# A change to a kernel

A Trainium2 kernel in raw Bass. Each change is traced through the code before it is run; then its result is given, and at the end why.

## The inputs

From the reference program:

~~~python
D_MODEL = 1024
BATCH = 1
SEQ = 1024
DEPTH = 1
GLA_HEADS = 4
GLA_DK = D_MODEL // 16
GLA_DV = D_MODEL // 8
GLA_RANK = 16
GLA_GATE_NORM = 16.0
ML_HEADS = 4
ML_DK = D_MODEL // 16
ML_DV = D_MODEL // 8
ML_CONV = 4
S5_GROUP = 16
S5_WIDTH = D_MODEL // 2
S5_GROUPS = S5_WIDTH // S5_GROUP
S5_STATE = 64
S5_DT_MIN = 0.001
S5_DT_MAX = 0.1
CHUNK = 64
FFN_HIDDEN = ((8 * D_MODEL + 767) // 768) * 256
N_BRANCH = 3
RMS_EPS = 1e-6
IN_SIZES = (
    GLA_HEADS * GLA_DK,
    GLA_HEADS * GLA_DK,
    GLA_HEADS * GLA_DV,
    GLA_RANK,
    GLA_HEADS * GLA_DV,
    ML_HEADS * ML_DK,
    ML_HEADS * ML_DK,
    ML_HEADS * ML_DV,
    ML_HEADS,
    ML_HEADS,
    ML_HEADS * ML_DV,
    S5_WIDTH,
    N_BRANCH * D_MODEL,
)
IN_DIM = sum(IN_SIZES)
DEPTH_2 = 2
MEM_LEN = 256
HEAD_DIM = 64
N_MIX_HEADS = D_MODEL // HEAD_DIM
N_MEM_HEADS = 4
N_TOK_HEADS = N_MIX_HEADS - N_MEM_HEADS
TOK_WIDTH = N_TOK_HEADS * HEAD_DIM
MEM_WIDTH = N_MEM_HEADS * HEAD_DIM
Q_LORA = 384
def setup_inputs(seed=0):
    out = dict(first_inputs(seed))
    for name, value in second_inputs(seed + 1).items():
        if name != "x":
            out[name + "_2"] = value
    return out
def setup_inputs(seed=0):
    import zlib
    import numpy as np
    out = dict(_drawn_inputs(seed))
    spreads = {}
    factors = {'ml_conv_b': 6.677,
     'ml_i_b': 7.322,
     's5_lam_re': 200.0,
     's5_glu_b': 8.0,
     'branch_gate_b': 8.0,
     'mla_q_norm_2': 8.0,
     'mla_kv_norm_2': 8.0,
     'lru_conv_b_2': 20.096,
     'lru_b_rgate_2': 64.0,
     'lru_b_igate_2': 56.961,
     'ln_g_2': 40.268,
     'ln_b_2': 21.52}
    for name, (base, spread) in spreads.items():
        noise = np.random.default_rng([zlib.crc32(name.encode()), seed]).standard_normal(out[name].shape)
        drawn = base * np.exp(spread * noise) if base else spread * noise
        out[name] = jnp.asarray(drawn.astype(out[name].dtype))
    for name, factor in factors.items():
        out[name] = (out[name] * factor).astype(out[name].dtype)
    return out
~~~

## The kernel

This version passes the check below. Parts that the changes do not touch are left out, as marked.

~~~python
import math
from contextlib import ExitStack
import numpy as np
import concourse.bass as bass
from concourse import mybir
F32 = mybir.dt.float32
F32R = mybir.dt.float32r
I32 = mybir.dt.int32
BF16 = mybir.dt.bfloat16
ACT = mybir.ActivationFunctionType
ALU = mybir.AluOpType
AX = mybir.AxisListType
P = 128
D = 1024
T = 1024
DT = D // P
HALF = 512
CH = T // P
# ... lines 19 to 29 left out
FT = FFN // P
TOK_HEADS = 12
MEM_HEADS = 4
MEM = 256
QK = 96
# ... lines 35 to 41 left out
    at = 0
# ... lines 43 to 54 left out
    at = 0
# ... lines 56 to 62 left out
    def __init__(self, sem, n=0):
        self.sem, self.n = sem, n
    def at(self, k):
        return self.sem, self.n + k
# ... lines 67 to 83 left out
    def __init__(self, sp=None, pe=None, act=None, dve=None, pool=None):
        self.sp, self.pe, self.act, self.dve, self.pool = sp, pe, act, dve, pool
# ... lines 86 to 92 left out
        at = next(first[2], None)
# ... lines 94 to 102 left out
def build(nc, a):
    ctx = ExitStack()
    with ctx:
        names = {}
        spans = []
        def sb_in(scope, name, shape, dt=F32, high=False):
            names[name] = names.get(name, 0) + 1
            name = f"{name}_sb{names[name]}"
            size = -(-int(np.prod(shape[1:])) * 4 // 32) * 32
            edges = sorted(spans)
            holes = list(zip([SBUF_LO] + [e for _, e in edges], [b for b, _ in edges] + [SBUF_HI]))
            fits = [(lo, hi) for lo, hi in holes if hi - lo >= size]
            assert fits, (name, size, holes)
            at = (fits[-1][1] - size) // 32 * 32 if high else fits[0][0]
            span = (at, at + size)
            spans.append(span)
            scope.callback(spans.remove, span)
            return nc.alloc_sbuf_tensor_at(name, shape, dt, offset=at)
        def sb_over(name, shape, dt, at):
            return nc.alloc_sbuf_tensor_at(name, shape, dt, offset=at)
# ... lines 123 to 128 left out
        def split_in(scope, name, n, cols=T, high=False):
# ... lines 130 to 133 left out
        def sem_again(name):
            return spare.pop(0) if spare else sem(name)
        def over(counts):
            for count, times in counts:
                spare.append(Count(count.sem, count.n + times))
        ps = ctx.enter_context(nc.psum_tensor("ps", [P, 8, HALF], F32))
        pair = [ps[:, 2 * p:2 * p + 2, :].rearrange("p a n -> p (a n)") for p in range(4)]
# ... lines 141 to 151 left out
        def C(name, lo=0, hi=None):
# ... lines 153 to 159 left out
        act_free = sem("act_free")
# ... lines 161 to 170 left out
        pe_s, pe_o, act_p, dve_o = sem("pe_s"), sem("pe_o"), sem("act_p"), sem("dve_o")
        free = {"act": act_free, "dve": dve_free}
# ... lines 173 to 204 left out
        def linear(nm, kt, rhs, plan, emit, own=None, ntok=T, split_to=None, aside=None,
                   aside_act=None):
            ktp = kt
            U = len(plan)
# ... lines 209 to 345 left out
        def token_major(chunks, cols, kt, lhs, dest, aside=None, aside_act=None):
# ... lines 347 to 350 left out
            with nc.Block() as block:
# ... lines 352 to 355 left out
                def _(pe):
                    for k in range(kt):
# ... lines 358 to 360 left out
                        lo = (k % per) * cols
# ... lines 362 to 472 left out
        def dense(at, nm, kt, rhs, plan, emit, banks, pace=1.0, store=None, jobs=None, needs=None, due=None,
                  keep=0):
# ... lines 475 to 583 left out
        def dense_tokens(at, lhs, dest, banks, pace=1.0, store=None):
# ... lines 585 to 597 left out
            def on_pe(pe):
                for c, (b, before, *_) in enumerate(jobs):
                    for k in range(DT):
# ... lines 601 to 606 left out
                        lo = k % 2 * HALF
# ... lines 608 to 651 left out
        def statistic(at, total, ready, banks, width, dg, st, root=True):
# ... lines 653 to 698 left out
        tokens = lambda h: slice(h * HALF, (h + 1) * HALF)
        LATE_HALVES = [(u, (0, 1)) for u in range(4)] + [(u, (h,)) for h in range(2) for u in range(4, 8)]
        EARLY_HALVES = [(u, (h,)) for h in range(2) for u in range(4)]
        def split_block(n, src, parts, mul=None, func=None):
# ... lines 703 to 779 left out
        with ExitStack() as scope:
# ... lines 781 to 794 left out
            K = lambda n: 15.0 + 3.2 * n
            N0 = S(ADA_EARLY) + 2.0
            def modulation():
# ... lines 798 to 816 left out
                def on_act(act, link):
# ... lines 818 to 822 left out
                    nc.scalar.activation(act0[:, 1:2], act0[:, 1:2], ACT.Copy).then_inc(act_free.sem, 8)
# ... lines 824 to 933 left out
            def memory_keys():
# ... lines 935 to 946 left out
                def on_pe(pe):
                    for layer in range(2):
# ... lines 949 to 960 left out
                        for part in range(2):
# ... lines 962 to 964 left out
                            for k in range(4 * part, 4 * part + 4):
                                lo = k % 4 * MEM
# ... lines 967 to 1104 left out
        def gate_to_memory(at, b, outbox, banks, pace, keep=0):
# ... lines 1106 to 1111 left out
        def merge_part(at, n, b, parts, scope, outbox, banks, pace=1.0, split_to=None, jobs=None, needs=None):
# ... lines 1113 to 1126 left out
            if split_to:
# ... lines 1128 to 1130 left out
                def round_sum(act, link):
                    for m in range(8):
                        yield at + (m + 1) * job + 2.6
                        act.wait_ge(free["dve"].sem, part.freed[m])
# ... lines 1135 to 1145 left out
            def fetch(sp):
                for m in range(8):
                    yield at + (m - 2) * (part.end - at) / 8 + 2.0 if m >= 2 else at - 12.0 + m
                    if m >= 2:
                        if split_to:
                            sp.wait_ge(lo_s.sem, m - 1)
                        else:
                            sp.wait_ge(free["dve"].sem, part.freed[m - 2])
# ... lines 1154 to 1168 left out
        with ExitStack() as s2:
# ... lines 1170 to 1196 left out
            def scores():
                def on_pe(pe):
                    for c4 in quads:
                        yield Z0 - 12.0 + 6.0 * c4
                        pe.wait_ge(free["act"].sem, q_in)
                        pe.wait_ge(free["dve"].sem, k_in)
# ... lines 1203 to 1216 left out
                    pe.wait_ge(free["act"].sem, small_in)
# ... lines 1218 to 1341 left out
            def rows(sp):
                yield heads_in.end + 3.0
                sp.wait_ge(free["act"].sem, small_in)
# ... lines 1345 to 1354 left out
        with ExitStack() as s2:
# ... lines 1356 to 1360 left out
            keys = grown[:].rearrange("p (c a d) -> p c a d", c=CH, a=2)
# ... lines 1362 to 1366 left out
            turned_s, keys_t, keys_s, state_t, state_s = (sem("gla_turned"), sem("gla_keys_turned"), sem("gla_keys"),
# ... lines 1368 to 1374 left out
            v_in = [(free[e].sem, free[e].n) for e in ("act", "dve")]
            S0 = values.end + 2.0
            def outputs():
                def on_pe(pe):
# ... lines 1379 to 1390 left out
                    pe.wait_ge(keys_s.sem, 4)
# ... lines 1392 to 1433 left out
                def on_act(act, link):
# ... lines 1435 to 1440 left out
                    for c in range(CH // 2):
# ... lines 1442 to 1444 left out
                        nc.scalar.activation(keys[:, 2 * c:2 * c + 2].rearrange("p c a d -> p (c a d)"), ps[:, c],
                                             ACT.Copy).then_inc(keys_s.sem, 1)
                    for h in range(HEADS):
                        yield S0 + 21.0 + 7.0 * h
                        act.wait_ge(y_t.sem, h + 1)
                        nc.scalar.activation(Y[:, h], pair[h % 2], ACT.Copy).then_inc(y_s.sem, 1)
# ... lines 1451 to 1519 left out
        with ExitStack() as s2:
# ... lines 1521 to 1532 left out
            def gating():
                def on_dve(dve, link):
                    for m in range(4):
                        yield gate.end * (m + 1) / 4 + 1.6
                        dve.wait_ge(free["act"].sem, b_gate + m + 1)
# ... lines 1538 to 1555 left out
            def convolution():
                times = [gate.end + (queries.end - gate.end) * (m + 1) / 4 for m in range(4)]
                def on_dve(dve, link):
                    for m, (out, box, before, _) in enumerate(conv_places):
                        yield times[m] + 1.6
                        dve.wait_ge(free["act"].sem, queries.freed[m])
# ... lines 1562 to 1905 left out
        with ExitStack() as scope:
# ... lines 1907 to 1922 left out
            pr = sb_in(scope, "ml_pr", [P, 2, T])
# ... lines 1924 to 1932 left out
            row_in, qk_in, v_in, og_in, units_s = (sem_again("ml_rows_loaded"), sem_again("ml_qk_loaded"),
# ... lines 1934 to 1949 left out
            U = lambda n: 44.0 + 10.5 * n
            INV = lambda t: U(4 * t + 3) + 13.0 - t
            def activation():
                def on_act(act, link):
                    for t in range(4):
                        yield 0.5 + 3.0 * t
                        nc.scalar.activation(by_block(Y[:, t]), by_step(u_[:, t]), ACT.Gelu_apprx_tanh).then_inc(gelu_s.sem, 1)
                        act.wait_ge(*gelu_s.at(t + 1))
                        nc.scalar.activation(YP[0][:, t], Y[:, t], ACT.Copy).then_inc(hi_s.sem, 1)
                def rest(eng, vec_eng, t, count):
                    eng.wait_ge(*hi_s.at(t + 1))
                    vec_eng.tensor_tensor(YP[1][:, t], Y[:, t], YP[0][:, t].bitcast(F32), ALU.subtract).then_inc(count.sem, 1)
                def on_dve(dve, link):
                    for t in (0, 2):
                        yield 3.6 + 3.0 * t
                        rest(dve, nc.vector, t, lo_dve)
                def on_pool(pool, link):
                    for t in (1, 3):
                        yield 3.6 + 3.0 * t
                        rest(pool, nc.gpsimd, t, lo_pool)
                return Part(None, None, on_act, on_dve, on_pool)
# ... lines 1971 to 1977 left out
            def gated():
                end = lambda u, h: glu.job_end[(u, (h,))]
                def on_dve(dve, link):
                    for h in range(2):
                        for u in range(4):
                            yield end(u, h) + 1.2
                            dve.wait_ge(free["act"].sem, glu.freed_half[(u, h)])
# ... lines 1985 to 2005 left out
            def memory():
                def on_sp(sp):
                    yield -20.0
                    for dst, row in ((G, 0), (lf, 1)):
                        sp.dma_start(dst[:], rows_out[row]).then_inc(row_in.sem, 16)
# ... lines 2011 to 2123 left out
                def on_act(act, link):
# ... lines 2125 to 2134 left out
                    for a_, bank in ((0, 2), (1, 0)):
                        yield 33.2 + 1.5 * a_
                        act.wait_ge(*alpha_t.at(a_ + 1))
                        nc.scalar.activation(qa[:, a_], pair[bank], ACT.Exp).then_inc(alpha_s.sem, 1)
# ... lines 2139 to 2171 left out
                def on_dve(dve, link):
# ... lines 2173 to 2176 left out
                    dve.wait_ge(*row_in.at(32))
# ... lines 2178 to 2300 left out
        with ExitStack() as scope:
# ... lines 2302 to 2429 left out
            def emit(e, link, m, cols, tile, src):
                if e == "act":
                    return nc.scalar.activation(hbox[:, m // 2, cols], src, ACT.Silu)
                link.eng.wait_ge(free["act"].sem, hidden.freed_half[(m - 1, cols.start // HALF)])
# ... lines 2434 to 2447 left out
        with ExitStack() as scope:
# ... lines 2449 to 2464 left out
            def emit(e, link, m, cols, tile, src):
# ... lines 2466 to 2469 left out
                link.eng.wait_ge(act_free.sem, b_act + m // 2 + 1)
# ... lines 2471 to 2536 left out
            def products():
# ... lines 2538 to 2545 left out
                def on_pe(pe):
                    for g in range(WINO):
                        banks = [4 * (g % 2) + b for b in range(4)]
                        for j in range(7):
                            yield G(g, j)
                            if j == 0:
                                if g == 1:
                                    pe.wait_ge(act_free.sem, first.freed[2])
# ... lines 2554 to 2701 left out
        with ExitStack() as scope:
# ... lines 2703 to 2719 left out
            steps = [(p, k) for p in range(4) for k in range(FT)]
# ... lines 2721 to 2728 left out
            def passes():
                def on_pe(pe):
                    for j, (p, k) in enumerate(steps):
# ... lines 2732 to 2735 left out
                        if k == 0 and p >= 2:
                            pe.wait_ge(act_free.sem, b_free + 4 * (p - 1))
# ... lines 2738 to 2747 left out
                def on_act(act, link):
                    def high():
# ... lines 2750 to 2763 left out
                    def results():
                        for p in range(4):
                            cols = tokens(p // 2)
                            for m in range(4):
# ... lines 2768 to 2774 left out
                                nc.scalar.activation(X2[:, n % 8, cols], ps[:, 4 * (p % 2) + m], ACT.Copy
                                                     ).then_inc(act_free.sem, 1)
                    return ordered(high(), weights(), results())
                def on_dve(dve, link):
                    def low():
                        for j in range(len(steps)):
                            yield max(j - RING + 1, 0) * STEP + 0.9
                            dve.wait_ge(*split_s.at(j + 1))
                            nc.vector.tensor_tensor(hs[1][:, j % RING], source(j), hs[0][:, j % RING].bitcast(F32),
                                                    ALU.subtract).then_inc(hid_s.sem, 1)
# ... lines 2785 to 2906 left out
        def attention(iters, U, dq, keys_n, scale, q_of, k_of, v_of, out_of, sfx, rounded, project=None, gating=None):
            causal = project is not None
# ... lines 2909 to 2934 left out
            after = {"act": [], "dve": []}
# ... lines 2936 to 2941 left out
            if causal:
                steps = [(u, t, s) for u in range(U) for t in range(2) for s in range(4 * t + 4)]
                last = lambda t: 4 * t + 3
            else:
                steps = [(u, t, s) for u in range(U) for t in range(2) for s in range(keys_n // P)]
# ... lines 2947 to 2949 left out
            base, b_s, b_o, b_p, b_do = pe_done.n, pe_s.n, pe_o.n, act_p.n, dve_o.n
            b_e = {"act": act_free.n, "dve": dve_free.n}
            s0 = stream["slot"]
            def val(i, per, value):
                if i is None:
                    return value
# ... lines 2956 to 2969 stand in the diff
                    else:
                        with eng.Fori(0, iters, 1) as i:
                            body(i)
                refilled = refill()
                assert not (causal and left)
                with nc.Block() as block:
# ... lines 2976 to 2982 left out
                    if causal:
                        @block.sync
                        def _(sp):
# ... lines 2986 to 2988 left out
                                sp.dma_start(raw_w[:, n % RAW], a["w"][n + RAW]).then_inc(w_full[n % RAW].sem, 16)
                            def to_row(u):
# ... lines 2991 to 3002 stand in the diff
                                if kind == "R":
# ... lines 3004 to 3013 stand in the diff
                                    pool.wait_ge(dve_o.sem, b_do + 2 * u)
                                    gating.product(pool, u // 2 - 1)
                                if kind == "S" and u == 0:
                                    gating.first(pool)
                                if kind == "S" and u == U - 1:
                                    gating.low(pool, U // 2 - 1)
                    @block.tensor
                    def _(pe):
                        def body(i):
                            reached = {"act": -1, "dve": -1}
                            def reads_of(e, value):
                                if value > reached[e]:
                                    reached[e] = value
                                    pe.wait_ge(free[e].sem, val(i, after[e][-1], value))
# ... lines 3028 to 3036 left out
                            def evacuated(e, job):
                                reads_of(e, b_e[e] + after[e][at[job]])
                            def weigh(n):
                                u, t, s = steps[n]
                                lo, hi = span(t, s)
                                g = 2 * u + t
# ... lines 3043 to 3049 stand in the diff
                                project.turn(pair_of(("V", u, 0)))
                            def maxima(u, b):
                                if causal and b == 0:
                                    evacuated("act", ("Q", u, 0))
                                    evacuated("dve", ("Q", u, 0))
                                o = pair_of(("A", u, b))
                                if causal:
# ... lines 3057 to 3064 stand in the diff
                                else:
                                    for j in range(4):
                                        mm = nc.tensor.matmul(
                                            o[:, j * MEM:(j + 1) * MEM],
                                            rounded(u)[0][:, (4 * b + j) * P:(4 * b + j + 1) * P],
                                            rounded(u)[1], start=True, stop=True)
# ... lines 3071 to 3075 left out
                            for kind, u in seq:
# ... lines 3077 to 3086 left out
                                elif kind == "R":
                                    evacuated("dve", ("A", u, 1))
                                    o = pair_of(("R", u, 0))
                                    for c in range(CH):
                                        mm = nc.tensor.matmul(o[dq:dq + 1, c * P:(c + 1) * P], mx[:, u % 2, c:c + 1],
                                                              ident, start=True, stop=True)
                                    mm.then_inc(pe_done.sem, 1)
                                if kind == "S":
# ... lines 3095 to 3100 stand in the diff
                                        _, t, s = steps[n]
                                        lo, hi = span(t, s)
# ... lines 3103 to 3111 stand in the diff
                                        mm.then_inc(pe_s.sem, 1)
                                        if causal and u + 1 < U and n - mine[0] == 1:
                                            turn_values(u + 1)
                                        if n > mine[0]:
                                            weigh(n - 1)
                                        if causal and u + 1 < U:
# ... lines 3118 to 3122 left out
                        looped(pe, body)
                    @block.scalar
                    def _(act):
# ... lines 3126 to 3131 stand in the diff
                            for kind, u in seq:
                                if kind == "V":
                                    take_part(i, "V", u)
                                if kind == "P":
# ... lines 3136 to 3142 stand in the diff
                                    else:
                                        put_off.append((u, j))
                                if kind == "S":
                                    for n, (u2, t, s) in enumerate(steps):
                                        if u2 != u:
# ... lines 3148 to 3156 stand in the diff
                                                               ).then_inc(act_free.sem, 1)
                                        if causal and u + 1 < U and n == step_at[(u, 0, 1)]:
                                            take_part(i, "V", u + 1)
                                        if causal and n == step_at[(u, 1, 0)] and put_off:
# ... lines 3161 to 3168 left out
                    def _(dve):
                        link = Link(dve, dve_own)
                        def take_maxima(i, u, b):
                            j = at[("A", u, b)]
                            dve.wait_ge(pe_done.sem, val(i, J, base + j + 1))
# ... lines 3174 to 3181 left out
                        def normalise(i, u, t):
                            mine = slice(64 * (u % 2), 64 * (u % 2) + 64)
                            other = slice(64 - 64 * (u % 2), 128 - 64 * (u % 2))
                            dve.wait_ge(pe_o.sem, val(i, len(steps), b_o + step_at[(u, t, last(t))] + 1))
                            link(nc.vector.reciprocal(rec[mine], ps[other, 6 + t]))
                            nc.vector.tensor_tensor(out_of(i, u)[:, HALF * t:HALF * (t + 1)], ps[mine, 6 + t],
                                                    rec[mine], ALU.mult).then_inc(dve_o.sem, 1)
                            dve.wait_ge(dve_o.sem, val(i, 2 * U, b_do + 2 * u + t + 1))
                        def body(i):
                            late = None
                            if i is not None:
                                link.loop(i, dve_links)
                            for kind, u in seq:
                                if kind == "P":
                                    j = at[("Q", u, 0)]
# ... lines 3197 to 3204 stand in the diff
                                    for b in range(CH if causal else 2):
                                        take_maxima(i, u, b)
                                if kind == "R":
                                    j = at[("R", u, 0)]
                                    dve.wait_ge(pe_done.sem, val(i, J, base + j + 1))
# ... lines 3210 to 3216 stand in the diff
                                                                ALU.mult).then_inc(dve_free.sem, 1)
                                if kind == "S":
                                    between = range(2) if causal and u + 1 < U else ()
# ... lines 3220 to 3234 left out
            act_free.n += after["act"][-1] * iters
            dve_free.n += after["dve"][-1] * iters
            pe_s.n += len(steps) * iters
            pe_o.n += len(steps) * iters
            act_p.n += len(steps) * iters
# ... lines 3240 to 3246 stand in the diff
                vm = sb_in(scope, "mem_v", [P, MEM // P, MEM_HEADS, P])
                qr = sb_in(scope, "mem_q_rounded", [64, MEM_HEADS, T], F32R)
                kr = sb_in(scope, "mem_k_rounded", [64, MEM_HEADS, MEM], F32R)
# ... lines 3250 to 3477 left out
        def last_products(tiles, z, g, hi, lo, gated_s, hi_s, lo_s, first):
            def on_dve(dve, link):
# ... lines 3480 to 3482 left out
                for n, m in enumerate(tiles):
                    yield -1.0 + 1.0 * n
                    dve.wait_ge(*hi_s.at(first + n + 1))
                    nc.vector.tensor_tensor(lo[:, m], z[:, m], hi[:, m].bitcast(F32), ALU.subtract).then_inc(lo_s.sem, 1)
            def on_act(act, link):
                for n, m in enumerate(tiles):
                    yield -2.5 + 2.0 * n
                    act.wait_ge(*gated_s.at(first + n + 1))
                    nc.scalar.activation(hi[:, m], z[:, m], ACT.Copy).then_inc(hi_s.sem, 1)
# ... lines 3492 to 3503 left out
        with ExitStack() as scope:
            hold(scope, hid_at + 2 * DT * T * 4, 5 * T * 4)
            c_hi = sb_over("latents_hi", [P, 5, T], F32R, hid_at + 2 * DT * T * 4)
# ... lines 3507 to 3512 stand in the diff
            turn_at = spans[-1][0]
            angles, sines = sem("rope_angles"), sem("rope_sines")
# ... lines 3515 to 3532 left out
            def rope_sines(act, link):
# ... lines 3534 to 3536 left out
                nc.scalar.activation(rot[96:128], ang[96:128], ACT.Sin).then_inc(sines.sem, 1)
            with ExitStack() as s2:
# ... lines 3539 to 3549 left out
                mx = sb_in(s3, "mem_max", [P, MEM_HEADS, CH])
                neg = sb_in(s3, "mem_max_rows", [MEM_HEADS * CH, P])
# ... lines 3552 to 3572 left out
                def latent_norm(at, tiles, weight, banks, spread):
                    n = len(tiles)
                    def on_act(act, link):
                        for t in tiles:
                            yield at + 1.6 * (t - tiles[0])
                            if t == 4:
                                act.wait_ge(act_free.sem, first.freed[0])
# ... lines 3580 to 3587 left out
                    def on_dve(dve, link):
# ... lines 3589 to 3594 left out
                        for t in tiles:
# ... lines 3596 to 3600 left out
                            nc.vector.scalar_tensor_tensor(tmp[t % 2][:], c[:, t], V(weight, t - tiles[0]),
                                                           pair[banks[0] // 2], ALU.mult, ALU.mult).then_inc(app_s.sem, 1)
# ... lines 3603 to 3620 left out
                rec = sb_over("mem_rec", [P, HALF], F32, ang_at + 8 * MEM)
                weight_of = lambda n: (p_low, p_high)[n % 4 // 2][:, n % 2]
                km_s, vm_s, qk_s, max_s, taken_s, neg_s, row_s, row_in = (
# ... lines 3624 to 3628 left out
                steps = [(u, t, c) for u in range(MEM_HEADS) for t in range(2) for c in range(2)]
                def memory_heads(A, S, pace, ready):
                    X = lambda n: S + pace * n
                    def on_sp(sp):
# ... lines 3633 to 3640 left out
                        sp.dma_start(mem_rows_out, neg[:]).then_inc(row_s.sem, 16)
                        sp.wait_ge(*row_s.at(16))
                        sp.dma_start(qm[64:65].rearrange("p u n -> p (u n)"),
                                     mem_rows_out.rearrange("(o c) j -> o (c j)", o=1)).then_inc(row_in.sem, 16)
# ... lines 3645 to 3666 left out
                    def on_pe(pe):
# ... lines 3668 to 3689 left out
                        for n, (u, t, c) in enumerate(steps):
                            yield X(n)
                            if n == 0:
                                pe.wait_ge(*row_in.at(16))
# ... lines 3694 to 3726 left out
                free_now = [lo_s.at(5), app_s.at(5), mean.done, (act_free.sem, first.freed[3]), (dve_free.sem, first.freed[1])]
# ... lines 3728 to 3738 left out
                Z = sb_in(z_scope, "z", [P, DT, T], high=True)
                z_at = spans[-1][0]
            cqs, ckvs = ((c_hi[:, lo:hi], c_lo[:, lo:hi]) for lo, hi in ((0, 3), (3, 5)))
            g = sb_in(g_scope, "gate2", [P, DT, T], high=True)
            g_at = spans[-1][0]
# ... lines 3744 to 3762 stand in the diff
                def tile(j):
                    return w_hi[:, n % RING, j], w_lo[:, n % RING, j]
                for part, parts, first, kt in (("K", ckvs, 3, 2), ("Q", cqs, 0, 3)):
# ... lines 3766 to 3770 left out
            def turn(o):
                for c in range(CH):
                    mm = nc.tensor.transpose(o[:, c * P:(c + 1) * P], vt[:, c * P:(c + 1) * P], ident)
# ... lines 3774 to 3790 stand in the diff
                def one(self, pool, m):
                    nc.gpsimd.tensor_tensor(Z[:, m], Z[:, m], g[:, m], ALU.mult).then_inc(gated_s.sem, 1)
                def first(self, pool):
                    pool.wait_ge(g_s.sem, g_s.n)
                    for m in (6, 7):
                        self.one(pool, m)
                def product(self, pool, m):
                    self.one(pool, m)
                def tiles(self, step):
                    return [(0, 6), (1, 7)] if step == 0 else [(step + 1, step - 1)]
                def high(self, act, step):
                    for n, m in self.tiles(step):
                        act.wait_ge(*gated_s.at(n + 1))
                        nc.scalar.activation(H[0][:, m], Z[:, m], ACT.Copy).then_inc(hi_s.sem, 1)
                def low(self, pool, step):
                    for n, m in self.tiles(step):
                        pool.wait_ge(*hi_s.at(n + 1))
                        nc.gpsimd.tensor_tensor(H[1][:, m], Z[:, m], H[0][:, m].bitcast(F32), ALU.subtract
                                                ).then_inc(lo_s.sem, 1)
# ... lines 3810 to 3816 stand in the diff
        qm_pairs = sb_in(pairs_scope, "lru_qm_pairs", [P, 2, T], high=True)
        from_h = moving(H)
# ... lines 3819 to 3837 left out
        with ExitStack() as scope:
# ... lines 3839 to 3871 left out
            def recurrence():
# ... lines 3873 to 3891 left out
                def on_act(act, link):
# ... lines 3893 to 3896 left out
                    for t in range(6):
# ... lines 3898 to 3901 left out
                        nc.scalar.activation(r[:, t % 2], pair[0], ACT.Sigmoid, bias=V("b_r", t)).then_inc(r_s.sem, 1)
                        yield G[t] + 4.2
                        act.wait_ge(*gates_t.at(2 * t + 2))
                        nc.scalar.activation(ig[:, t % 2], pair[1], ACT.Sigmoid, bias=V("b_i", t)).then_inc(i_s.sem, 1)
# ... lines 3906 to 3918 left out
                def on_dve(dve, link):
# ... lines 3920 to 3929 left out
                    def convolution():
                        for t in range(6):
                            yield JOB * (t + 1) + 1.5
                            dve.wait_ge(act_free.sem, inputs.freed[t])
# ... lines 3934 to 3968 left out
            def gating():
                at = [closing.job_end[(m, (0, 1))] for m in range(6)]
                def gated(dve):
                    for m in range(6):
                        yield at[m] + 1.6
                        dve.wait_ge(act_free.sem, closing_in[m])
# ... lines 3975 to 4035 left out
    at, parts = 0, []
# ... lines 4037 to 4084 left out
        at, n = VEC[name]
# ... lines 4086 to 4106 left out
        at, n = CONST[name]
# ... lines 4108 to 4163 left out
~~~

## The check

Each version is built for the chip and then run in the instruction-level simulator with its race detector on. The run must end, and the outputs must be finite and agree with the reference within bounds. A version can fail by a data race, a semaphore race, a deadlock, NaN or inf, wrong values, a read of memory that it has not written, or a refusal by the build. The simulator fills memory that was never written with NaN and refuses most reads of bytes that still belong to an earlier tile. The race detector takes semaphore waits and drains, with what follows from them, as order. Queue order serves between TensorE's matmuls and transposes, except in the row-tile case below; on another engine it does not order a compute instruction's write after an earlier compute instruction's read, whatever the distance. It also counts as data races, when nothing orders them, two engines on one PSUM bank and 32-partition quadrant, reads included; two matmuls from different row tiles of one tiling mode into one bank and quadrant; and two Pool instructions in which different Q7 cores both read or both write the same 16 partitions, the cores being counted from each operand's start partition. A wait on an engine's compute instruction covers its earlier compute instructions. Most reads of SBUF or PSUM bytes last written under another tensor's name are refused, padding included.

## Change 1, to the kernel above

~~~diff
--- before.py
+++ after.py
@@ -2956,14 +2956,15 @@
                 assert value >= 0
                 return i * per + value
             with ExitStack() as scope:
-                mx = sb_in(scope, "att_max" + sfx, [P, 2, CH])
-                pr = sb_in(scope, "att_p" + sfx, [P, 4, HALF])
+                mx = sb_in(scope, "att_max" + sfx, [P, 2, CH], high=causal)
+                PR = 3 if causal else 4
+                pr = [sb_in(scope, f"att_p{sfx}{j}", [P, HALF], high=causal and j < 2) for j in range(PR)]
                 rec = sb_in(scope, "att_rec" + sfx, [P, HALF])
-                t_b = sb_in(scope, "att_tb" + sfx, [P, T]) if causal else None
                 if causal:
-                    neg = sb_in(scope, "att_neg" + sfx, [CH, 2, P])
+                    neg = [q_of(0)[QK:QK + CH, b * P:(b + 1) * P].bitcast(F32R) for b in range(2)]
                     row_out = nc.dram_tensor("att_rows", (2, CH * P), F32, kind="Internal").ap()
                     row_s, row_in = sem_again("att_rows_written"), sem_again("att_rows_loaded")
+                    low_s = sem_again("att_low_parts")
                 def looped(eng, body):
                     if iters == 1:
                         body(None)
@@ -2991,12 +2992,12 @@
                                 if u >= 2:
                                     sp.wait_ge(*row_in.at(16 * (u - 1)))
                                 sp.wait_ge(dve_free.sem, b_e["dve"] + after["dve"][at[("R", u, 0)]])
-                                sp.dma_start(row_out[u % 2].rearrange("(c j) -> c j", j=P), neg[:, u % 2]
+                                sp.dma_start(row_out[u % 2].rearrange("(c j) -> c j", j=P), neg[u % 2].bitcast(F32)
                                              ).then_inc(row_s.sem, 16)
                                 sp.wait_ge(*row_s.at(16 * (u + 1)))
                                 if u:
                                     sp.wait_ge(*row_in.at(16 * u))
-                                sp.dma_start(q_of(u)[dq:dq + 1], row_out[u % 2:u % 2 + 1]).then_inc(row_in.sem, 16)
+                                sp.dma_start(project.row(u), row_out[u % 2:u % 2 + 1]).then_inc(row_in.sem, 16)
                             for kind, u in seq:
                                 if kind == "P" and u < 2 or kind == "R" and u >= 2:
                                     feed(u)
@@ -3004,10 +3005,21 @@
                                     to_row(u)
                         @block.gpsimd
                         def _(pool):
+                            def key_low(u):
+                                pool.wait_ge(act_free.sem, b_e["act"] + after["act"][at[("K", u, 0)]])
+                                project.key_low(u).then_inc(low_s.sem, 1)
+                            def query_low(u):
+                                for e in ("act", "dve"):
+                                    pool.wait_ge(free[e].sem, b_e[e] + after[e][at[("Q", u, 0)]])
+                                project.query_low(u).then_inc(low_s.sem, 1)
                             for kind, u in seq:
+                                if kind == "P":
+                                    key_low(u)
                                 if kind == "P" and u < 2:
+                                    query_low(u)
                                     rest_of_slot(pool, None, s0 + u + RING, U)
                                 if kind == "S" and 0 < u < U - 1:
+                                    query_low(u + 1)
                                     rest_of_slot(pool, None, s0 + u + 1 + RING, U)
                                 if kind == "R" and u and u % 2 == 0:
                                     gating.low(pool, u // 2 - 1)
@@ -3043,7 +3055,7 @@
                                 pe.wait_ge(act_p.sem, val(i, len(steps), b_p + n + 1))
                                 if s == 0 and (g >= 2 or i is not None):
                                     pe.wait_ge(dve_o.sem, val(i, 2 * U, b_do + g - 1))
-                                nc.tensor.matmul(ps[:, 6 + t, lo - HALF * t:HALF], v_of(u, s), pr[:, n % 4, 0:hi - lo],
+                                nc.tensor.matmul(ps[:, 6 + t, lo - HALF * t:HALF], v_of(u, s), pr[n % PR][:, 0:hi - lo],
                                                  start=(s == 0), stop=(s == last(t))).then_inc(pe_o.sem, 1)
                             def turn_values(u):
                                 evacuated("act", ("K", u, 0))
@@ -3057,8 +3069,8 @@
                                     n_keys = (b + 1) * P
                                     for lo in range(0, n_keys, HALF):
                                         hi = min(lo + HALF, n_keys)
-                                        nc.tensor.matmul(o[:, lo:hi], rounded(u)[0][:, b * P:(b + 1) * P],
-                                                         rounded(u)[1][:, lo:hi], start=True,
+                                        nc.tensor.matmul(o[:, lo:hi], rounded(u)[0][0:QK, b * P:(b + 1) * P],
+                                                         rounded(u)[1][0:QK, lo:hi], start=True,
                                                          stop=(hi != n_keys))
                                     mm = nc.tensor.matmul(o[:, b * P:n_keys], masks_r[:, 0], masks_r[:, 1],
                                                           start=False, stop=True)
@@ -3095,6 +3107,7 @@
                                     evacuated("dve", ("R", u, 0))
                                     if causal:
                                         evacuated("act", ("V", u, 0))
+                                        pe.wait_ge(*low_s.at(2 * u + 2))
                                         pe.wait_ge(*row_in.at(16 * (u + 1)))
                                     mine = [n for n, st in enumerate(steps) if st[0] == u]
                                     for n in mine:
@@ -3103,9 +3116,19 @@
                                         if n >= 2 or i is not None:
                                             pe.wait_ge(act_p.sem, val(i, len(steps), b_p + n - 1))
                                         diag = causal and s >= 4 * t
-                                        mm = nc.tensor.matmul(ps[:, 4 + n % 2, 0:hi - lo],
-                                                              k_of(u)[0:dq + 1, s * P:(s + 1) * P],
-                                                              q_of(u)[0:dq + 1, lo:hi], start=True, stop=not diag)
+                                        o, keys = ps[:, 4 + n % 2, 0:hi - lo], slice(s * P, (s + 1) * P)
+                                        if causal:
+                                            q_hi, k_hi = rounded(u)
+                                            q_lo, k_lo = project.low(u)
+                                            nc.tensor.matmul(o, k_hi[0:QK + 1, keys], q_hi[0:QK + 1, lo:hi], start=True,
+                                                             stop=False)
+                                            nc.tensor.matmul(o, k_hi[0:QK, keys], q_lo[:, lo:hi], start=False,
+                                                             stop=False)
+                                            mm = nc.tensor.matmul(o, k_lo[:, keys], q_hi[0:QK, lo:hi], start=False,
+                                                                  stop=not diag)
+                                        else:
+                                            mm = nc.tensor.matmul(o, k_of(u)[0:dq + 1, keys], q_of(u)[0:dq + 1, lo:hi],
+                                                                  start=True, stop=True)
                                         if diag:
                                             mm = nc.tensor.matmul(ps[:, 4 + n % 2, 0:P], masks_r[:, 0], masks_r[:, 2],
                                                                   start=False, stop=True)
@@ -3126,6 +3149,8 @@
                         def take_part(i, part, u):
                             j = at[(part, u, 0)]
                             act.wait_ge(pe_done.sem, val(i, J, base + j + 1))
+                            if part == "K" and u:
+                                act.wait_ge(*low_s.at(2 * u - 1))
                             project.take(part, u, pair[j % 2]).then_inc(act_free.sem, 1)
                         def body(i):
                             put_off = []
@@ -3136,7 +3161,7 @@
                                     take_part(i, "K", u)
                                     j = at[("Q", u, 0)]
                                     act.wait_ge(pe_done.sem, val(i, J, base + j + 1))
-                                    project.round_query(pair[j % 2])
+                                    project.round_query(u, pair[j % 2])
                                     if u < 2:
                                         project.take_query(u, pair[j % 2]).then_inc(act_free.sem, 1)
                                         round_slot(act, i, s0 + u + RING, U)
@@ -3148,9 +3173,9 @@
                                             continue
                                         lo, hi = span(t, s)
                                         act.wait_ge(pe_s.sem, val(i, len(steps), b_s + n + 1))
-                                        if n >= 4 or i is not None:
-                                            act.wait_ge(pe_o.sem, val(i, len(steps), b_o + n - 3))
-                                        nc.scalar.activation(pr[:, n % 4, 0:hi - lo], ps[:, 4 + n % 2, 0:hi - lo],
+                                        if n >= PR or i is not None:
+                                            act.wait_ge(pe_o.sem, val(i, len(steps), b_o + n - PR + 1))
+                                        nc.scalar.activation(pr[n % PR][:, 0:hi - lo], ps[:, 4 + n % 2, 0:hi - lo],
                                                              ACT.Exp, scale=scale).then_inc(act_p.sem, 1)
                                         if causal and n == step_at[(u, 0, 0)] and put_off:
                                             project.take_query(put_off[0][0], pair[put_off[0][1] % 2]
@@ -3197,8 +3222,11 @@
                                     dve.wait_ge(pe_done.sem, val(i, J, base + j + 1))
                                     q_ = q_of(u)[64:96]
                                     nc.vector.tensor_tensor(q_, pair[j % 2][64:96], rot[64:96], ALU.mult)
-                                    link(nc.vector.tensor_tensor(t_b[64:96], pair[j % 2][96:128], rot[96:128], ALU.mult))
-                                    link(nc.vector.tensor_tensor(q_, q_, t_b[64:96], ALU.add))
+                                    for t in range(2):
+                                        link(nc.vector.tensor_tensor(rec[64:96], pair[j % 2][96:128, tokens(t)],
+                                                                     rot[96:128, tokens(t)], ALU.mult))
+                                        link(nc.vector.tensor_tensor(q_[:, tokens(t)], q_[:, tokens(t)], rec[64:96],
+                                                                     ALU.add))
                                     nc.vector.tensor_copy(rounded(u)[0][64:96], q_).then_inc(dve_free.sem, 1)
                                     dve.wait_ge(dve_free.sem, val(i, after["dve"][-1], b_e["dve"] + after["dve"][j]))
                                 if kind == "A":
@@ -3210,7 +3238,7 @@
                                     if causal:
                                         if u >= 2:
                                             dve.wait_ge(*row_s.at(16 * (u - 1)))
-                                        nc.vector.tensor_scalar(neg[:, u % 2], pair[j % 2][0:CH, 0:P], -1.0, None, ALU.mult
+                                        nc.vector.tensor_scalar(neg[u % 2], pair[j % 2][0:CH, 0:P], -1.0, None, ALU.mult
                                                                 ).then_inc(dve_free.sem, 1)
                                     else:
                                         nc.vector.tensor_scalar(q_of(u)[dq:dq + 1], pair[j % 2][dq:dq + 1], -1.0, None,
@@ -3240,7 +3268,7 @@
             dve_o.n += 2 * U * iters
             if causal:
                 stream["slot"] += U * iters
-                over([(row_s, 16 * U), (row_in, 16 * U)])
+                over([(row_s, 16 * U), (row_in, 16 * U), (low_s, 2 * U)])
         def memory_branch(layer, qm, Z, pairs=None, behind=(), pairs_scope=None):
             with ExitStack() as scope:
                 km = sb_in(scope, "mem_k", [65, MEM_HEADS, MEM])
@@ -3507,6 +3535,7 @@
             c_lo = sb_in(scope, "latents_lo", [P, 5, T], F32R)
             rot = sb_in(scope, "rot", [P, T])
             kh = sb_in(scope, "kh", [QK + 1, 2, T])
+            kh_at = spans[-1][0]
             ang = sb_in(rope_scope, "rope_ang", [P, T])
             ang_at = spans[-1][0]
             turn = sb_in(rope_scope, "rope_turn", [P, T])
@@ -3744,19 +3773,28 @@
             H = sb_over("z0_hi", [P, DT, T], F32R, g_at), sb_over("z0_lo", [P, DT, T], F32R, z_at)
             g_s = sem_again("closing_gate_loaded")
             begin([(g_s, g[:], closing_out), (g_s, Z[:, 6:8], mem_z_out)])
-            qh = sb_in(scope, "qh", [QK + 1, 2, T])
+            qh = sb_in(scope, "qh", [QK + CH, 2, T])
+            low = (sb_over("q_low", [QK, 2, T], F32R, spans[-1][0]), sb_over("k_low", [QK, 2, T], F32R, kh_at))
             vh = sb_in(scope, "vh", [P, 2, CH, P])
             vt = sb_in(scope, "vt", [P, T])
-            qr = sb_in(scope, "q_rounded", [QK, T], F32R)
-            kr = sb_in(scope, "k_rounded", [QK, T], F32R)
-            masks_r = sb_in(scope, "masks_short", [P, 3, P], BF16)
+            qr = sb_in(scope, "q_rounded", [QK + 1, 2, T], F32R)
+            q_rows = sb_over("q_rows", [QK + 1, 2, T], F32, spans[-1][0])
+            kr = sb_in(scope, "k_rounded", [QK + 1, 2, T], F32R)
+            keys_s = sem_again("k_turned_rounded")
+            masks_r = sb_in(scope, "masks_short", [P, 3, P], BF16, high=True)
             with nc.Block() as block:
                 @block.vector
                 def _(dve):
                     for j, name in enumerate(("ident", "mask_qk", "mask_kq")):
                         nc.vector.tensor_copy(masks_r[:, j], C(name))
                     nc.vector.memset(vh[:], 1.0)
-                    nc.vector.tensor_copy(kr[64:96], kh[64:96, 0])
+                    for b in range(2):
+                        nc.vector.tensor_copy(kr[64:QK + 1, b], kh[64:QK + 1, 0]).then_inc(keys_s.sem, 1)
+                    dve.wait_ge(*keys_s.at(2))
+                    for b in range(2):
+                        nc.vector.tensor_tensor(low[1][64:96, b], kh[64:96, b], kr[64:96, b].bitcast(F32),
+                                                ALU.subtract)
+            over([(keys_s, 2)])
             def project(pe, i, u, pair_of, s0):
                 n = s0 + u
                 pe.wait_ge(w_split.sem, at_turn(i, TOK_HEADS, n + 1))
@@ -3774,17 +3812,25 @@
                 mm.then_inc(pe_done.sem, 1)
             def take(part, u, src):
                 if part == "K":
-                    nc.scalar.activation(kr[0:64], src[0:64], ACT.Copy)
-                    nc.scalar.activation(kh[0:64, u % 2], src[0:64], ACT.Copy)
+                    nc.scalar.activation(kr[0:64, u % 2], src[0:64], ACT.Copy)
                     return nc.scalar.activation(vt[:], src[:], ACT.Copy)
                 return nc.scalar.activation(vh[:, u % 2, :, 64 * (u % 2):64 * (u % 2) + 64],
                                             src.rearrange("p (c d) -> p c d", d=P)[:, :, 64:128], ACT.Copy)
-            def round_query(src):
-                nc.scalar.activation(qr[0:64], src[0:64], ACT.Copy)
+            def round_query(u, src):
+                nc.scalar.activation(qr[0:64, u % 2], src[0:64], ACT.Copy)
+            def key_low(u):
+                return nc.gpsimd.tensor_tensor(low[1][0:64, u % 2], vt[0:64], kr[0:64, u % 2].bitcast(F32),
+                                               ALU.subtract)
+            def query_low(u):
+                return nc.gpsimd.tensor_tensor(low[0][:, u % 2], qh[0:96, u % 2],
+                                               qr[0:96, u % 2].bitcast(F32), ALU.subtract)
             def take_query(u, src):
                 return nc.scalar.activation(qh[0:64, u % 2], src[0:64], ACT.Copy)
             project.take, project.turn = take, turn
             project.round_query, project.take_query = round_query, take_query
+            project.key_low, project.query_low = key_low, query_low
+            project.low = lambda u: (low[0][:, u % 2], low[1][:, u % 2])
+            project.row = lambda u: q_rows[QK:QK + 1, u % 2]
             gated_s, hi_s, lo_s = sem_again("z0_gated"), sem_again("z0_hi"), sem_again("z0_lo")
             class Gating:
                 order = [6, 7, 0, 1, 2, 3, 4]
@@ -3810,7 +3856,7 @@
             attention(1, TOK_HEADS, QK, T, QK ** -0.5, lambda u: qh[:, u % 2], lambda u: kh[:, u % 2],
                       lambda u, s: vh[:, u % 2, s],
                       lambda i, u: Z[64 * (u % 2):64 * (u % 2) + 64, u // 2],
-                      "_t", lambda u: (qr[:], kr[:]), project=project, gating=Gating())
+                      "_t", lambda u: (qr[:, u % 2], kr[:, u % 2]), project=project, gating=Gating())
         lru_scope = ctx.enter_context(ExitStack())
         pairs_scope = ctx.enter_context(ExitStack())
         g_mem = sb_in(lru_scope, "lru_closing_mem", [P, 2, T], high=True)
~~~

### Trace

1. Hunks in order.
- `mx` moves high. `pr` becomes a list of 3 causal (4 otherwise) [P,512] tiles. `t_b` goes. `neg` becomes F32R views of `qh` rows 96..103, columns 0..127 and 128..255 of buffer 0. `low_s` is new.
- The SP queue sends `neg[u % 2]` to `row_out`, then loads `project.row(u)`.
- Pool gains `key_low` and `query_low`, each incrementing `low_s`.
- `weigh` indexes `pr[n % PR]`. `maxima` cuts its operands to rows 0:96.
- PE scores wait for `low_s` 2u+2 and use three F32R products in banks 4 and 5.
- ACT waits for `low_s` 2u-1 before K, `round_query` takes `u`, and the `pr` wait follows PR.
- DVE rotates in two halves through `rec`. `over` gains `low_s`.
- `kh_at`, `q_low` over `qh`, `k_low` over `kh`, two-buffer `qr` and `kr`, and `q_rows` over `qr` are new. A setup block fills the constant key rows.

2. Does the three-slot `pr` ring keep its order? At n=3, slot 0 is rewritten after `b_o + 3 - 3 + 1` = `b_o`+1, which is the product of n=0. At n=4 the wait is `b_o`+2, the reader of slot 1. The non-causal form gives n-3 as before. `weigh` uses the same index, so the ring agrees at both ends.

3. Do the `low_s` numbers match? Pool issues key 0 (1), query 0 (2), key 1 (3), query 1 (4). After that come key 2 at P2 (5) and query 2 at S1 (6), through to query 11 at S10 (24). PE needs 2u+2: 2 for head 0, 4 for head 1, 24 for head 11. These values assume P(u+1) precedes S(u) in the Pool walk and P(u+2) does not. The definition of `seq` is left out, but the ACT side has Q(u+1) put off until S(u), which fits. `over` adds 2U = 24, which agrees. All increments come from Pool.

4. Can `vt` be overwritten while Pool reads `vt[0:64]`? ACT at K(u) waits for 2u-1, and key_low(u-1) is increment 2(u-1)+1 = 2u-1. That closes it. For head 1 the wait is 1 and key 0 needs only ACT's K(0), so there is no cycle.

5. Are the low parts overwritten too early? key_low(2) writes `low[1][0:64, 0]`, last read by the scores of head 0. Pool waits for ACT's K(2), and ACT waited for the PE projection of head 2, issued after those scores. A wait on a PE instruction covers its earlier ones. The same chain covers `kr[0:64, 0]`, `qr[0:64, 0]` and DVE's write to `qh[64:96, 0]`. `query_low` waits for both engines' Q counts, so both halves of `qh` and `qr` are complete before it reads.

6. DVE's `rec` takes over from `t_b`. In each half the product into `rec` is linked, and so is the addition that reads it; the first unlinked product into `q_` is covered by the next link. `normalise` ends with a `dve_o` wait before another use of `rec`. One input of each product is in PSUM, and the addition has both SBUF inputs at partition 64. Operands and order both hold.

7. Is `neg` safe inside `qh`? `q_low` has only 96 partitions, so rows 96..103 are never covered by it. DVE writes eight partitions starting at 96 from PSUM partitions 0..7, a legal move. The rewrite at u>=2 waits for `row_s` 16(u-1), the store of u-2. SP reads under the name `qh`, as written. The F32R output makes the row rounded, and both DMA sides are F32, so HWDGE performs no cast, which the Trainium skill's DMA page reserves for SWDGE.

8. Setup: `kr[64:QK + 1, b]` takes rows 64..96 from `kh[..., 0]`, giving both buffers the rotated keys and the row used with the maxima. DVE waits for 2 on `keys_s` before subtracting. It writes `low[1][64:96, b]` over the exact bytes of `kh[64:96, b]` it reads, element by element, same dtype width. `kh[64:96, 1]` was an operand of the former odd-head scores, so it had been written. Rows 0..63 of `k_low` come from Pool before PE reads them. Row 96 of `kh` is not needed again.

9. Names: who writes each byte that the new scores read?
- `k_hi[0:QK + 1]` is `kr`: rows 0..63 by ACT, rows 64..96 by DVE, all under `k_rounded`.
- `q_lo` and `k_lo` are written by Pool and setup under `q_low` and `k_low`.
- `q_hi[0:QK + 1]` is `qr[:, u % 2]`: rows 0..63 come from `round_query`, rows 64..95 from `rounded(u)[0][64:96]`, both under `q_rounded`.
- Row 96 of `q_hi` has one writer only, `sp.dma_start(project.row(u), ...)`. `project.row` is `q_rows[QK:QK + 1, u % 2]`, and `q_rows` is a separate tensor, made by `sb_over("q_rows", ..., F32, spans[-1][0])`.

10. Follow head 0. DVE writes `neg[0]` at R(0), SP stores it and waits for `row_s` 16. SP then loads partition 96, columns 0..1023 of buffer 0 under `q_rows`, and `row_in` reaches 16. PE waits for 16 and issues `matmul(o, k_hi[0:QK + 1, keys], q_hi[0:QK + 1, lo:hi])`, which reads that partition as `q_rounded`. Could an earlier access hide this? `maxima` is cut to 0:QK, and no printed write to `q_rounded` touches row 96. The semaphore orders the bytes but does not alter the name. The stated rule refuses most reads of bytes last written under another name, and a matmul's operand is not shown to be an exception. The first score product of head 0 meets it on every schedule.

11. Remaining places. The PSUM group: first product start, second and third add, and the diagonal mask closes it, or the third product where there is no mask; one group is open per bank, so no bits are cleared midway. Matmuls with 97 rows use the tile at row 0, as do those with 96. Numerically, hi·hi + hi·lo + lo·hi is close to the fp32 product, and the row is already rounded. Space: `qr` and `kr` add 12 KiB together, while `t_b`, one `pr` slot and `neg` save about 7 KiB; the full map is left out, so no total can be formed.

12. Weighing: the ring, the `low_s` counts, the reuse of `vt`, `rec` and the `qh` tail, and the accumulation flags hold. The fault is the maxima row, loaded as `q_rows` and read as `q_rounded`, met at the first score matmul. The lesser risk is a build refusal over space or the F32R row. The forecast is a refused read in the simulator.

Verdict before the run: it reads memory that it has not written, or goes out of bounds (chance of passing: 27 in 100).

### Result

The version read memory that it had not written, or went out of bounds.

~~~text
RuntimeError: Attempt to read data for sbuf tensor q_rounded_sb1_17258 (id: 162) accessed memory that's potentially conflicting with
  - q_rows_17259 (line 122, 
~~~

## Trying a fix

Steps 9 and 10 found it: `q_rounded_sb1` in the message is `qr`, and `q_rows` is the alias that `project.row` loads; the message is cut after "line 122". A repair needs an F32 landing row and an engine write of row 96 into `qr`.

~~~diff
--- before.py
+++ after.py
@@ -2966,4 +2966,5 @@
                     row_s, row_in = sem_again("att_rows_written"), sem_again("att_rows_loaded")
                     low_s = sem_again("att_low_parts")
+                    row_r = sem_again("att_row_rounded")
                 def looped(eng, body):
                     if iters == 1:
@@ -3109,5 +3110,5 @@
                                         evacuated("act", ("V", u, 0))
                                         pe.wait_ge(*low_s.at(2 * u + 2))
-                                        pe.wait_ge(*row_in.at(16 * (u + 1)))
+                                        pe.wait_ge(*row_r.at(u + 1))
                                     mine = [n for n, st in enumerate(steps) if st[0] == u]
                                     for n in mine:
@@ -3241,4 +3242,7 @@
                                         nc.vector.tensor_scalar(neg[u % 2], pair[j % 2][0:CH, 0:P], -1.0, None, ALU.mult
                                                                 ).then_inc(dve_free.sem, 1)
+                                        dve.wait_ge(*row_in.at(16 * (u + 1)))
+                                        nc.vector.tensor_copy(rounded(u)[0][dq:dq + 1], project.row(u)
+                                                              ).then_inc(row_r.sem, 1)
                                     else:
                                         nc.vector.tensor_scalar(q_of(u)[dq:dq + 1], pair[j % 2][dq:dq + 1], -1.0, None,
@@ -3269,5 +3273,5 @@
             if causal:
                 stream["slot"] += U * iters
-                over([(row_s, 16 * U), (row_in, 16 * U), (low_s, 2 * U)])
+                over([(row_s, 16 * U), (row_in, 16 * U), (low_s, 2 * U), (row_r, U)])
         def memory_branch(layer, qm, Z, pairs=None, behind=(), pairs_scope=None):
             with ExitStack() as scope:
@@ -3779,5 +3783,4 @@
             vt = sb_in(scope, "vt", [P, T])
             qr = sb_in(scope, "q_rounded", [QK + 1, 2, T], F32R)
-            q_rows = sb_over("q_rows", [QK + 1, 2, T], F32, spans[-1][0])
             kr = sb_in(scope, "k_rounded", [QK + 1, 2, T], F32R)
             keys_s = sem_again("k_turned_rounded")
@@ -3831,5 +3834,5 @@
             project.key_low, project.query_low = key_low, query_low
             project.low = lambda u: (low[0][:, u % 2], low[1][:, u % 2])
-            project.row = lambda u: q_rows[QK:QK + 1, u % 2]
+            project.row = lambda u: kh[QK:QK + 1, u % 2]
             gated_s, hi_s, lo_s = sem_again("z0_gated"), sem_again("z0_hi"), sem_again("z0_lo")
             class Gating:
~~~

The load lands in row 96 of `kh`, free after setup and outside the 96 rows of `k_low`; DVE then writes row 96 of `qr` as F32R, and PE waits for that copy. SP's wait on R(u) orders the row's reuse, and no space is added. The new risks are one more semaphore, DVE waiting inside R(u) among left-out lines, and a second fault hidden by the first. A pass is somewhat likelier than not. Chance of passing: 62 in 100.

The patched version passed the check.

The run confirms that a DVE write of row 96 under `q_rounded` meets the check; the patched version was not run on a chip. The fault is cured, but with more order than needed: DVE now waits in R(u) for `row_in`, so whatever DVE issues next is ordered after the load as well. "A repair needs an F32 landing row and an engine write" goes further than the name rule, which asks only for a last write under the reader's name.

## Why change 1 failed

The deciding rule is the check's own: most reads of bytes last written under another tensor's name are refused, this matmul's among them, however well a semaphore orders them. Before the change SP loaded the row into `q_of(u)[dq:dq + 1]` and the scores read `q_of(u)[0:dq + 1]`, one tensor.

On this point a chip would not be harmed, as far as the code shows: the full `row_in` count means that the row has landed before the matmul.

The trace in hindsight. Steps 9 and 10 decided it.

Step 11 is false in "`qr` and `kr` add 12 KiB together". Each grows from T to 2·T columns, 4096 to 8192 bytes per partition, so together they add 8 KiB. The 7 KiB saved (4 for `t_b`, 2 for one `pr` slot, 1 for `neg`) is right, leaving about 1 KiB of growth.

Steps 3 and 5 rested on the left-out `seq`, and step 6's links rested on the left-out `Link`. The patch rests on `seq` too, since DVE's copy into row 96 of `qr` must follow the scores of head u-2, which read the same buffer. The patched version keeps the `low_s` waits, the `pr` ring and the overlays `q_low` and `k_low` unchanged. Its pass settles those doubts, and the doubt over space, for the build and the simulator only. It does not settle whether the build takes a row that a DMA loads straight into `qr`, because DVE now writes that row as F32R.

To carry over. When a change lays a second tensor over a buffer, for another dtype or for any other reason, list for each range of bytes the name of its last writer and of its next reader. A semaphore between them does not satisfy a check that goes by name, while a last write under the reader's own name does.
